# A change to a kernel

A Trainium2 kernel in Tile. Each change is traced through the code before it is run; then its result is given, and at the end why.

## The inputs

From the reference program:

~~~python
D_MODEL = 1024
BATCH = 1
SEQ = 256
DEPTH = 2
D_MIX = D_MODEL
D_RG = D_MIX // 2
RG_BLOCKS = 8
RG_BLOCK_W = D_RG // RG_BLOCKS
CONV_W = 4
RG_C = 8.0
GLA_HEADS = 4
GLA_VD = D_MIX - D_RG
GLA_KD = GLA_VD // 2
GLA_DK = GLA_KD // GLA_HEADS
GLA_DV = GLA_VD // GLA_HEADS
GLA_RANK = 16
GLA_TAU = 16.0
GLA_CHUNK = 64
D_IN = 2 * D_RG + 2 * GLA_KD + 2 * GLA_VD + GLA_RANK
D_FF = 2816
N_EXPERTS = 8
TOP_K = 2
N_DENSE = (DEPTH + 1) // 2
N_MOE = DEPTH // 2
EPS = 1e-6
kernel_name = "hybrid_rglru_gla_moe_adaln_trunk"
_drawn_inputs = setup_inputs
def setup_inputs(seed: int = 0) -> dict:
    key = jax.random.key(seed)
    ks = jax.random.split(key, 32)
    def nrm(k, shape, scale):
        return scale * jax.random.normal(k, shape, jnp.float32)
    a0 = jax.random.uniform(ks[13], (DEPTH, D_RG), jnp.float32, 0.9, 0.999)
    a_root = a0 ** (1.0 / RG_C)
    rg_lambda = jnp.log(a_root) - jnp.log1p(-a_root)
    return {
        "x": nrm(ks[0], (BATCH, SEQ, D_MODEL), 1.0),
        "c": nrm(ks[1], (BATCH, D_MODEL), 1.0),
        "ada_w": nrm(ks[2], (DEPTH, D_MODEL, 6 * D_MODEL), 0.5 * D_MODEL ** -0.5),
        "ada_b": nrm(ks[3], (DEPTH, 6 * D_MODEL), 0.01),
        "norm_mix_g": 1.0 + nrm(ks[4], (DEPTH, D_MODEL), 0.05),
        "norm_ffn_g": 1.0 + nrm(ks[5], (DEPTH, D_MODEL), 0.05),
        "w_in": nrm(ks[6], (DEPTH, D_MODEL, D_IN), D_MODEL ** -0.5),
        "rg_conv_w": nrm(ks[7], (DEPTH, CONV_W, D_RG), CONV_W ** -0.5),
        "rg_conv_b": nrm(ks[8], (DEPTH, D_RG), 0.01),
        "rg_wa": nrm(ks[9], (DEPTH, RG_BLOCKS, RG_BLOCK_W, RG_BLOCK_W), RG_BLOCK_W ** -0.5),
        "rg_ba": nrm(ks[10], (DEPTH, D_RG), 0.01),
        "rg_wx": nrm(ks[11], (DEPTH, RG_BLOCKS, RG_BLOCK_W, RG_BLOCK_W), RG_BLOCK_W ** -0.5),
        "rg_bx": nrm(ks[12], (DEPTH, D_RG), 0.01),
        "rg_lambda": rg_lambda,
        "gla_wg2": nrm(ks[14], (DEPTH, GLA_RANK, GLA_KD), GLA_RANK ** -0.5),
        "gla_bg": nrm(ks[15], (DEPTH, GLA_KD), 0.1),
        "gla_norm_g": 1.0 + nrm(ks[16], (DEPTH, GLA_DV), 0.05),
        "w_out": nrm(ks[17], (DEPTH, D_MIX, D_MODEL), D_MIX ** -0.5),
        "ffn_w1": nrm(ks[18], (N_DENSE, D_MODEL, D_FF), D_MODEL ** -0.5),
        "ffn_w3": nrm(ks[19], (N_DENSE, D_MODEL, D_FF), D_MODEL ** -0.5),
        "ffn_w2": nrm(ks[20], (N_DENSE, D_FF, D_MODEL), D_FF ** -0.5),
        "router_w": nrm(ks[21], (N_MOE, D_MODEL, N_EXPERTS), D_MODEL ** -0.5),
        "moe_w1": nrm(ks[22], (N_MOE, N_EXPERTS, D_MODEL, D_FF), D_MODEL ** -0.5),
        "moe_w3": nrm(ks[23], (N_MOE, N_EXPERTS, D_MODEL, D_FF), D_MODEL ** -0.5),
        "moe_w2": nrm(ks[24], (N_MOE, N_EXPERTS, D_FF, D_MODEL), D_FF ** -0.5),
        "final_g": 1.0 + nrm(ks[25], (D_MODEL,), 0.05),
    }
def setup_inputs(seed=0):
    import zlib
    import numpy as np
    out = dict(_drawn_inputs(seed))
    spreads = {}
    factors = {'rg_conv_b': 4.403, 'rg_ba': 64.0, 'rg_bx': 44.518, 'gla_bg': 3.915, 'gla_norm_g': 3.926}
    for name, (base, spread) in spreads.items():
        noise = np.random.default_rng([zlib.crc32(name.encode()), seed]).standard_normal(out[name].shape)
        drawn = base * np.exp(spread * noise) if base else spread * noise
        out[name] = __import__('jax').numpy.asarray(drawn.astype(out[name].dtype))
    for name, factor in factors.items():
        out[name] = (out[name] * factor).astype(out[name].dtype)
    return out
~~~

## The kernel

This version passes the check below. Parts that the changes do not touch are left out, as marked.

~~~python
from contextlib import ExitStack
import concourse.bass as bass
import concourse.tile as tile
from concourse import mybir
from concourse._compat import with_exitstack
from concourse.masks import make_identity
F32 = mybir.dt.float32
F32R = mybir.dt.float32r
BF16 = mybir.dt.bfloat16
I32 = mybir.dt.int32
AF = mybir.ActivationFunctionType
ALU = mybir.AluOpType
AX = mybir.AxisListType
PSUM = bass.MemoryType.PSUM
P = 128
H = 64
SEQ, D, DEPTH = 256, 1024, 2
NT = SEQ // P
KD = D // P
DFF = 2816
KF = DFF // P
NE = 8
# ... lines 23 to 30 stand in the diff
X_AT = 0
# ... lines 32 to 40 stand in the diff
    off = 0
    for name, n in (
        ("nmg", 16), ("nfg", 16), ("cT", 8), ("convw", 32), ("convb", 8), ("ba", 8),
        ("bx", 8), ("lam", 8), ("bg", 4), ("glag", 2), ("rw", 64), ("ab", 96),
    ):
        _COLS[name] = (off, n)
        off += n
    return off
NCOLS = _plan_cols()
@with_exitstack
def trunk(
    ctx: ExitStack,
# ... lines 53 to 63 left out
    f1: bass.AP,
    f3: bass.AP,
    f2: bass.AP,
    m1: bass.AP,
    m3: bass.AP,
    m2: bass.AP,
    fg: bass.AP,
    out: bass.AP,
):
    nc = tc.nc
    pe, dve, act, pool = nc.tensor, nc.vector, nc.scalar, nc.gpsimd
# ... lines 75 to 82 stand in the diff
    banks = [front.enter_context(tc.tile_pool(name="psa", bufs=4, space=PSUM))]
    uid = [0]
    def nm(s):
        uid[0] += 1
        return f"{s}{uid[0]}"
    def pa():
        return banks[0].tile([P, 512], F32, tag="a", name=nm("pa"))
    def pb():
        return psb.tile([P, 512], F32, tag="b", name=nm("pb"))
    def pm():
        return psm.tile([P, 512], F32, tag="m", name=nm("pm"))
    def const(shape, dt, name, pl=cst):
        return pl.tile(shape, dt, tag=name, name=name)
    BANKS = (pm, pm, pa, pa)
    pools = [rawp]
    once = []
    last_load = []
    def slot():
        if once:
            pl = once.pop(0)
        else:
            pl = pools.pop(0)
            pools.append(pl)
        if callable(pl):
            return pl()
        return pl.tile([P, 2048], F32, tag="raw", name=nm("raw"))
    def load(ap):
        t = slot()
        last_load[:] = [nc.sync.dma_start(t[:], ap)]
        return t
    def split(src, n=1024):
        hi = splp.tile([P, 1024], F32R, tag="whi", name=nm("whi"))
        lo = splp.tile([P, 1024], F32R, tag="wlo", name=nm("wlo"))
        with ExitStack() as order:
            if holds:
                for i in holds.pop(0):
                    order.enter_context(tc.issue_after(i.ins))
            act.activation(hi[:, :n], src, AF.Copy)
            dve.tensor_tensor(lo[:, :n], src, hi[:, :n].bitcast(F32), op=ALU.subtract)
        return hi, lo
    holds = []
    def hold(*plan):
        holds[:] = [behind for n, *behind in plan for _ in range(n)]
    def mm3(ps, l_hi, l_lo, r_hi, r_lo, first, last):
        pe.matmul(ps, l_hi, r_hi, start=first, stop=False)
        pe.matmul(ps, l_hi, r_lo, start=False, stop=False)
        return pe.matmul(ps, l_lo, r_hi, start=False, stop=last)
    cv = const([P, NCOLS], F32, "cv")
    act.dma_start(cv[:], cols)
    xs = const([P, NT, D], F32, "xs")
# ... lines 133 to 143 left out
    cs = const([P, KD], F32, "cs")
    act.activation(cs[:], col("cT", 0, 8), AF.Silu)
    cact = const([P, KD, 32], F32, "cact", pre)
    dve.tensor_copy(cact[:], cs[:].unsqueeze(2).to_broadcast([P, KD, 32]))
# ... lines 148 to 175 left out
    pool.affine_select(cmf[:], cmf[:], pattern=[[1, P]], compare_op=ALU.is_ge, fill=0.0,
                       base=0, channel_multiplier=-1)
# ... lines 178 to 180 left out
    def transpose(o, i):
        return pe.transpose(o, i, ident[:i.shape[0], :i.shape[0]])
    gate_m = const([P, D], F32, "gate_m", pre)
    gate_f = const([P, D], F32, "gate_f")
# ... lines 185 to 188 left out
    def ada(layer, kind, on_dve=True, bank=pb):
        n = ("sh_m", "sc_m", "gt_m", "sh_f", "sc_f", "gt_f").index(kind)
        is_gate = kind[:2] == "gt"
        acc = pre.tile([P, D], F32, tag="acc", name=nm("acc"))
# ... lines 193 to 200 left out
        if not on_dve:
            ps = bank()
# ... lines 203 to 217 left out
        if is_gate:
# ... lines 219 to 221 left out
            dst = gate_m if kind == "gt_m" else gate_f
# ... lines 223 to 229 left out
        else:
            r = P
            if on_dve:
                r = 64
                ps = pm()
# ... lines 235 to 239 left out
            tp = pm()
            for b in range(4):
                transpose(tp[:, b * P:b * P + r], row[:r, b * P:(b + 1) * P])
            tv = tp[:].rearrange("p (b i h c) -> p c i h b", i=2, h=2, c=32)[:, 0]
# ... lines 244 to 256 left out
        queue.extend([g, 4] for g in slices)
    def left():
        return sum(n for _, n in queue)
# ... lines 260 to 262 left out
        for _ in range(n):
# ... lines 264 to 283 left out
    def norm(kind, layer, h_hi, h_lo, alone=False):
        turned = []
# ... lines 286 to 299 left out
        def modulate():
            a, b = mod["sc_" + kind, layer], mod["sh_" + kind, layer]
            marks = []
            for j in range(4):
                tv = turned[j][:].rearrange("p (k t) -> p k t", k=2)
                h = pre.tile([P, 2, SEQ], F32, tag="h32", name=nm("h32"), bufs=2)
                for kk in range(2):
                    k = 2 * j + kk
                    ai = act.activation(h[:, kk, :], tv[:, kk, :], AF.Identity, bias=b[:, k:k + 1],
                                        scale=a[:, k:k + 1])
                o = slice(2 * j, 2 * j + 2)
                dve.tensor_copy(h_hi[:, o, :], h[:])
                di = dve.tensor_tensor(h_lo[:, o, :], h[:], h_hi[:, o, :].bitcast(F32), op=ALU.subtract)
# ... lines 313 to 322 left out
    def stationary_pair(ps, unit, h_hi, h_lo):
        parts = [split(unit[:, 0:1024]), split(unit[:, 1024:2048])]
        pv = ps.rearrange("p (b t) -> p b t", b=2)
        for b in range(2):
            for k in range(KD):
                hi, lo = parts[k // 4]
# ... lines 329 to 334 left out
    def residual(units, l_hi, l_lo, gate, block, n_fill=0, keep=0):
        acc = [[pb(), pb()], [pa(), pa()]]
        n = 2 * len(units)
        def add(k0, parts, t, c):
            for i, (hi, lo) in enumerate(parts):
                k = k0 + i
                last = mm3(acc[t][c][:], l_hi[:, k, t * P:(t + 1) * P], l_lo[:, k, t * P:(t + 1) * P],
                           hi[:, c * 512:(c + 1) * 512], lo[:, c * 512:(c + 1) * 512], k == 0, k == n - 1)
            return last
# ... lines 344 to 353 left out
        parts = parts_of(len(units) - 2) + parts_of(len(units) - 1)
# ... lines 355 to 363 left out
    def mixer(layer, fills, h_hi, h_lo, after_norm, next_block):
        with (tc.tile_pool(name=f"mix{layer}", bufs=1) as mp,
              tc.tile_pool(name=f"mid{layer}", bufs=1, side="right", reuse_waits="tile") as md):
# ... lines 367 to 465 left out
            tp = pm()
            tv = tp[:].rearrange("p (t b c) -> p t b c", t=2, b=2)
# ... lines 468 to 486 left out
            def natural(u0, dst, func):
                ps = [pa(), pa()]
                for i in range(2):
                    w = load_fill(win[layer, u0 + i], fills[u0 + i])
                    for j in range(2):
                        hi, lo = split(w[:, j * 1024:(j + 1) * 1024])
# ... lines 493 to 501 left out
            vg = cst.tile([P, NT, D], F32, tag="xn", name=nm("vg"))
# ... lines 503 to 521 left out
            for i in range(2):
                ps = pa()
# ... lines 524 to 560 left out
            for b in range(2):
                tp = pm()
                tv = tp[:].rearrange("p (h t) -> p h t", h=2)
# ... lines 564 to 572 left out
    def dense(layer, per_unit, h_hi, h_lo, next_block):
        fill(AT_DENSE)
        with tc.tile_pool(name="ffn", bufs=1) as fp:
            a_hi = fp.tile([P, KF, SEQ], F32R, tag="a_hi", name="a_hi")
            a_lo = fp.tile([P, KF, SEQ], F32R, tag="a_lo", name="a_lo")
            for u in range(11):
                p1, p3 = pa(), pa()
# ... lines 580 to 588 left out
            last = residual([f2[i] for i in range(11)], a_hi, a_lo, gate_f, next_block(), n_fill=1, keep=LATE_ADA)
# ... lines 590 to 592 left out
    def router_set():
        layer = DEPTH - 1
        A, B = mod["sc_f", layer], mod["sh_f", layer]
# ... lines 596 to 605 left out
    def router_block():
        rwa, lb = ready["rwa"], ready["lb"]
        l = const([P, NT, NE], F32, "l")
        xT = cst.tile([P, KD, SEQ], F32, tag="xn", name="xT")
# ... lines 610 to 612 left out
        def block(t, c):
# ... lines 614 to 617 left out
            tp = pm()
            tv = tp[:].rearrange("p (k s) -> p k s", k=4)
# ... lines 620 to 634 left out
    def experts():
        A, B = mod["sc_f", DEPTH - 1], mod["sh_f", DEPTH - 1]
        l, rss = ready["l"], ready["rss"]
        front.close()
        banks[:] = [ctx.enter_context(tc.tile_pool(name=n, bufs=b, space=PSUM, reuse_waits="tile"))
                    for n, b in (("psi", 3), ("pso", 1))]
        ep = ctx.enter_context(tc.tile_pool(name="moe", bufs=1, reuse_waits="tile"))
        def et(shape, name, dt=F32, bufs=1):
            return ep.tile(shape, dt, tag=name, name=nm(name), bufs=bufs)
        more = ctx.enter_context(tc.tile_pool(name="more", bufs=MORE, side="right", reuse_waits="tile"))
        first = ctx.enter_context(ExitStack())
        ahead = first.enter_context(tc.tile_pool(name="ahead", bufs=AHEAD, side="right", reuse_waits="tile"))
        once.extend([ahead] * AHEAD + [more] * MORE + [rawp] * RAW_BUFS)
        once.append(lambda: cst.tile([P, 2048], F32, tag="xn", name=nm("raw")))
        once.append(lambda: et([P, 2048], "big"))
        pools[:] = [more] * MORE + [rawp] * RAW_BUFS
        t_hi, t_lo = et([P, NT, D], "t_hi", F32R), et([P, NT, D], "t_lo", F32R)
        tri8 = et([P, NE, NE], "tri8")
        pool.memset(tri8[:], 1.0)
        pool.affine_select(tri8[:], tri8[:], pattern=[[1, NE], [-1, NE]], compare_op=ALU.is_gt, fill=0.0,
                           base=0, channel_multiplier=0)
        gt_, eq_ = et([P, NT, NE, NE], "gt_"), et([P, NT, NE, NE], "eq_")
        le = l[:].unsqueeze(3).to_broadcast([P, NT, NE, NE])
        lj = l[:].unsqueeze(2).to_broadcast([P, NT, NE, NE])
        dve.tensor_tensor(eq_[:], lj, le, op=ALU.is_equal)
        dve.tensor_tensor(eq_[:], eq_[:], tri8[:].unsqueeze(1).to_broadcast([P, NT, NE, NE]), op=ALU.mult)
        dve.tensor_tensor(gt_[:], lj, le, op=ALU.is_gt)
        dve.tensor_tensor(gt_[:], gt_[:], eq_[:], op=ALU.add)
        rank = et([P, NT, NE], "rank")
        dve.tensor_reduce(rank[:], gt_[:], axis=AX.X, op=ALU.add)
        sel = et([P, NT, NE], "sel")
        dve.tensor_scalar(sel[:], rank[:], 2.0, None, op0=ALU.is_lt)
        selb = et([P, NT, NE], "selb", BF16)
        dve.tensor_copy(selb[:], sel[:])
        mx = et([P, NT], "mx")
        dve.tensor_reduce(mx[:], l[:], axis=AX.X, op=ALU.max)
        gates = et([P, NT, NE], "gates")
        dve.tensor_tensor(gates[:], l[:], mx[:].unsqueeze(2).to_broadcast([P, NT, NE]), op=ALU.subtract)
        expd = act.activation(gates[:], gates[:], AF.Exp)
        dve.tensor_tensor(gates[:], gates[:], sel[:], op=ALU.mult)
        den = et([P, NT], "den")
        dve.tensor_reduce(den[:], gates[:], axis=AX.X, op=ALU.add)
        dve.reciprocal(den[:], den[:])
        dve.tensor_tensor(gates[:], gates[:], den[:].unsqueeze(2).to_broadcast([P, NT, NE]), op=ALU.mult)
        tri, oneb = et([P, P], "tri", BF16), et([P, P], "oneb", BF16)
        pool.memset(tri[:], 1.0)
        pool.affine_select(tri[:], tri[:], pattern=[[1, P]], compare_op=ALU.is_gt, fill=0.0,
                           base=0, channel_multiplier=-1)
        pool.memset(oneb[:], 1.0)
        pp = pm()
# ... lines 685 to 688 left out
        pos = et([P, NT, NE], "pos")
        dve.scalar_tensor_tensor(pos[:], pv, 1.0, sel[:], op0=ALU.add, op1=ALU.mult)
        iota_i = et([P, 2, P], "h32", I32, bufs=2)[:, 0, :]
        pool.iota(iota_i, pattern=[[1, P]], base=1, channel_multiplier=0)
        iota = et([P, P], "iota")
        dve.tensor_copy(iota[:], iota_i)
        def turned(oh, dt):
            tp = pm()
            tv = tp[:, :SEQ].rearrange("p (t s) -> p t s", t=NT)
            for t in range(NT):
                transpose(tv[:, t, :], oh[:, t, :].bitcast(F32))
            o = et([P, NT, P], "oht", dt, bufs=4)
            act.activation(o[:], tv, AF.Copy)
            return o
        idx_i = et([P, NE], "idx_i", I32)
# ... lines 704 to 712 stand in the diff
            o = et([P, NE], name)
            m, eq = placed["m"], placed["eq"]
            dve.tensor_tensor(eq[:], m[:], src.unsqueeze(1).to_broadcast(sq), op=ALU.mult)
            dve.tensor_reduce(o[:], eq[:], axis=AX.X, op=ALU.add)
            return o
        def place():
            cnt_ps = pm()
            for t in range(NT):
                pe.matmul(cnt_ps[:, :NE], oneb[:], selb[:, t, :], start=(t == 0), stop=(t == NT - 1))
            cnt, key = et([P, NE], "cnt"), et([P, NE], "key")
            act.activation(cnt[:], cnt_ps[:, :NE], AF.Copy)
            pool.tensor_scalar(key[:], cnt[:], float(NE), None, op0=ALU.mult)
            pool.tensor_tensor(key[:], key[:], idx[:], op=ALU.subtract)
            pool.memset(key[:, 0:1], 2.0 * SEQ * NE)
            kj, ke = key[:].unsqueeze(1).to_broadcast(sq), key[:].unsqueeze(2).to_broadcast(sq)
            m, eq = (ep.tile(sq, F32, tag=n_, name=nm(n_)) for n_ in ("pm_", "pe_"))
            def summed(v):
                for n_ in (4, 2, 1):
                    pool.tensor_tensor(v[:, :, :n_], v[:, :, :n_], v[:, :, n_:2 * n_], op=ALU.add)
                return v[:, :, 0]
            pool.tensor_tensor(m[:], kj, ke, op=ALU.subtract)
            pool.tensor_scalar(m[:], m[:], 0.0, 1.0, op0=ALU.max, op1=ALU.min)
            rank = summed(m)
            pool.tensor_tensor(eq[:], rank.unsqueeze(1).to_broadcast(sq), idx[:].unsqueeze(2).to_broadcast(sq),
                               op=ALU.subtract)
            pool.tensor_tensor(eq[:], eq[:], eq[:], op=ALU.mult)
            pool.tensor_scalar(eq[:], eq[:], 1.0, -1.0, op0=ALU.min, op1=ALU.mult)
            pool.tensor_scalar(m[:], eq[:], 1.0, None, op0=ALU.add)
            pool.tensor_tensor(eq[:], m[:], idx[:].unsqueeze(1).to_broadcast(sq), op=ALU.mult)
            number_i = et([P, NE], "number_i", I32)
            pool.tensor_copy(number_i[:], summed(eq))
            placed.update(m=m, eq=eq, cnt=cnt, number=number_i)
        def place_rest():
            for name, src in (("pos", pos), ("gates", gates)):
                placed[name] = [by_place(src[:, t, :], f"{name}_p{t}") for t in range(NT)]
            over_f = by_place(placed["cnt"][:], "over_f")
            dve.tensor_tensor(over_f[:], over_f[:], cap[:], op=ALU.is_gt)
            over = et([P, NE + 1], "over", I32)
            dve.tensor_copy(over[:, :NE], over_f[:])
            most = et([P, 1], "most")
            dve.tensor_reduce(most[:], over_f[:], axis=AX.X, op=ALU.max)
            dve.tensor_copy(over[:, NE:], most[:])
            past = et([P, NT, NE], "past")
            for t in range(NT):
                dve.tensor_tensor(past[:, t, :], placed["pos"][t][:], cap[:], op=ALU.subtract)
            placed.update(past=past, over=over)
        def of_place(w_, p, u):
            if p and p not in ids:
                with tc.issue_after(last_load[0].ins):
                    ids[p] = nc.values_load(placed["number"][0:1, p:p + 1], engines=(mybir.EngineType.SP,),
                                            min_val=0, max_val=NE - 1)
# ... lines 764 to 792 stand in the diff
                    dve.tensor_scalar(r32[:], rss[t][:], 32.0, None, op0=ALU.mult)
                    with ExitStack() as order:
                        if t == NT - 1:
                            order.enter_context(tc.issue_after(ready["xT"].ins))
                            order.enter_context(tc.issue_after(ohi.ins))
                        act.activation(t_hi[:, t, :], xs[:, t, :], AF.Copy, scale=r32[:])
# ... lines 799 to 982 stand in the diff
                for i in range(2):
# ... lines 984 to 990 stand in the diff
        def steps(p):
            for c in range(6):
                a = inner(p, c)
                def rest_of(c=c, a=a):
# ... lines 995 to 1001 stand in the diff
                    if c == 5 and not wide_place(p) and (p - WIDE) % 2 and p + 1 < NE:
                        prepare(tuple(range(p + 1, min(p + 3, NE))))
                yield rest_of
            acc = None
# ... lines 1006 to 1011 stand in the diff
                            last_gain()
                yield rest_of
        def all_steps(places):
            for p in places:
                yield from steps(p)
        prepare((0,))
        streams = [all_steps(range(WIDE)), all_steps(range(WIDE, NE))]
        left_over = None
        for i in map(int, TURNS):
            rest_of = next(streams[i])
            if left_over:
                left_over()
            left_over = rest_of
        left_over()
        fgt = aa["fgt"]
        fin = et([P, NT, D], "big")
        def last_norm():
            for t in range(NT):
                for c in range(2):
                    square(t, c)
                rs = rms(t)
# ... lines 1033 to 1101 stand in the diff
        return norm(kind, layer, *hs[kind, layer], alone)
    hs = {}
    put(ada(0, "sh_m", *ON[7]), ada(0, "sc_m", *ON[7]))
    fill(X_AT)
    nc.sync.dma_start(xs[:], x.rearrange("(b p) d -> p b d", p=P))
    block, modulate = fresh("m", 0, True)
    for t in range(NT):
        for c in range(2):
            block(t, c)
    rest()
    modulate()
# ... lines 1113 to 1120 left out
def _layouts(np, a):
# ... lines 1122 to 1125 left out
    def k_units(w, cols):
        w = w.reshape(KD, P, -1, 256)
# ... lines 1128 to 1133 left out
    cols = np.concatenate([
# ... lines 1135 to 1137 left out
        a["router_w"][0].reshape(KD, P, NE).transpose(1, 0, 2).reshape(P, KD * NE),
# ... lines 1139 to 1151 left out
    return {
        "x": f(a["x"].reshape(SEQ, D)),
        "cols": f(cols),
        "ada_w": f(a["ada_w"].reshape(DEPTH, 4, 2, P, 6, D).transpose(0, 4, 1, 3, 2, 5).reshape(DEPTH, 6, 4, P, 2 * D)),
        "ada_b": f(a["ada_b"]),
        "win": np.stack([win_units(w) for w in a["w_in"]]),
        "winf": f(a["w_in"][:, :, 2560:].reshape(DEPTH, KD, P, 16).transpose(0, 2, 1, 3).reshape(DEPTH, P, P)),
# ... lines 1159 to 1165 left out
        "m1": np.stack([moe_units(w) for w in a["moe_w1"][0]]),
        "m3": np.stack([moe_units(w) for w in a["moe_w3"][0]]),
# ... lines 1168 to 1170 left out
def kernel(**inputs):
# ... lines 1172 to 1179 left out
    for name, a in laid.items():
        arrays[f"in_{name}_dram"] = a
        args.append(nc.dram_tensor(f"in_{name}_dram", a.shape, _mybir.dt.from_np(a.dtype), kind="ExternalInput").ap())
    args.append(nc.dram_tensor("out_0_dram", (SEQ, D), F32, kind="ExternalOutput").ap())
# ... lines 1184 to 1187 left out
~~~

## The check

Each version is built for the chip and then run in the instruction-level simulator with its race detector on. The run must end, and the outputs must be finite and agree with the reference within bounds. A version can fail by a data race, a semaphore race, a deadlock, NaN or inf, wrong values, a read of memory that it has not written, or a refusal by the build. The simulator fills memory that was never written with NaN and refuses most reads of bytes that still belong to an earlier tile. Tile gives a tile its slot at its first write; tiles of one tag take their slots in the order in which the code first writes them, while other ready work may be reordered; a deadlock over slots is found when the kernel is built.

## Change 1, to the kernel above

~~~diff
--- before.py
+++ after.py
@@ -23,8 +23,8 @@
 EPS = 1e-6
 TAU = 16.0
 RAW_BUFS = 6
-MORE = 4
-AHEAD = 3
+MORE = 7
+AHEAD = 2
 SPLIT_BUFS = 5
 HOLD_N = {0: (1, 0, 0, 0, 3), "f": (0,), 1: (2, 0, 0, 0, 2)}
 LATE_ADA = 0
@@ -32,9 +32,9 @@
 AT_DENSE = 4
 ON = ((False,), (False,), (True,), (True,), (True,), (True,), (False,), (False,), (False,), (True,))
 FILLS = ((2, 1, 1, 1, 1, 1, 1, 1, 1, 2), (0, 0, 1, 3, 0, 0, 0, 0, 0, 0))
-HOLD_E = (0, 2, 1, 1, 1)
+GROUPS = ((64, 32), (64, 64), (64, 32), (64,), (64,), (64,), (64,), (32,))
+SLOTS = tuple(sum(g) for g in GROUPS)
 WIDE = 3
-Q = 32
 TURNS = "00000" + "110" * 18 + "10" * 4 + "11111"
 _COLS = {}
 def _plan_cols():
@@ -75,8 +75,8 @@
     cst = ctx.enter_context(tc.tile_pool(name="cst", bufs=1))
     wk = ctx.enter_context(tc.tile_pool(name="wk", bufs=2))
     rawp = ctx.enter_context(tc.tile_pool(name="rawp", bufs=RAW_BUFS))
-    splp = ctx.enter_context(tc.tile_pool(name="splp", bufs=SPLIT_BUFS))
     front = ctx.enter_context(ExitStack())
+    splp = front.enter_context(tc.tile_pool(name="splp", bufs=SPLIT_BUFS))
     pre = front.enter_context(tc.tile_pool(name="pre", bufs=1))
     psb = ctx.enter_context(tc.tile_pool(name="psb", bufs=2, space=PSUM))
     psm = ctx.enter_context(tc.tile_pool(name="psm", bufs=2, space=PSUM))
@@ -704,9 +704,8 @@
         pool.iota(idx_i[:], pattern=[[1, NE]], base=0, channel_multiplier=0)
         idx, cap = et([P, NE], "idx"), et([P, NE], "cap")
         pool.tensor_copy(idx[:], idx_i[:])
-        pool.memset(cap[:, :WIDE], float(P))
-        pool.memset(cap[:, WIDE:NE - 1], float(H))
-        pool.memset(cap[:, NE - 1:], float(Q))
+        for p in range(NE):
+            pool.memset(cap[:, p:p + 1], float(SLOTS[p]))
         sq = [P, NE, NE]
         placed, ids = {}, {}
         def by_place(src, name):
@@ -764,29 +763,21 @@
             return w_[0, u] if p == 0 else w_[bass.ds(ids[p], 1), u].rearrange("o p n -> (o p) n")
         def wide_place(p):
             return p < WIDE
-        def slots(p):
-            return P if wide_place(p) else H if p < NE - 1 else Q
         def gate_of(p, t):
             return (gates[:, t, 0:1] if p == 0 else placed["gates"][t][:, p:p + 1])
+        def one_hot(dst, p, t, lo, n):
+            slot_of = pos[:, t, 0:1] if p == 0 else placed["pos"][t][:, p:p + 1]
+            return dve.tensor_scalar(dst, iota[:, lo:lo + n].unsqueeze(1).to_broadcast([P, dst.shape[1], n]), slot_of,
+                                     None, op0=ALU.is_equal)
         xe = {}
         def prepare(places):
-            oh = et([P, NT, 2, P], "oh", F32R)
-            at = {}
-            for i, p in enumerate(places):
-                n = slots(p)
-                lo_ = i * P + (0 if i else P - n)
-                at[p] = lo_, lo_ + n
+            n = sum(SLOTS[p] for p in places)
+            oh = et([P, NT, P], "oh", F32R)
+            at = 0
+            for p in places:
                 for t in range(NT):
-                    slot_of = pos[:, t, 0:1] if p == 0 else placed["pos"][t][:, p:p + 1]
-                    if wide_place(p):
-                        ohi = dve.tensor_scalar(oh[:, t, i, :], iota[:], slot_of, None, op0=ALU.is_equal)
-                    else:
-                        ohi = dve.tensor_scalar(oh[:, t, i, :].rearrange("p (i s) -> p i s", s=n),
-                                                iota[:, :n].unsqueeze(1).to_broadcast([P, P // n, n]), slot_of, None,
-                                                op0=ALU.is_equal)
-            base, end = at[places[0]][0], at[places[-1]][1]
-            n = end - base
-            marks = []
+                    ohi = one_hot(oh[:, t:t + 1, at:at + SLOTS[p]], p, t, 0, SLOTS[p])
+                at += SLOTS[p]
             if places[0] == 0:
                 for t in range(NT):
                     r32 = et([P, 1], f"r32_{t}")
@@ -799,184 +790,118 @@
                         dve.scalar_tensor_tensor(t_lo[:, t, :], xs[:, t, :], r32[:], t_hi[:, t, :].bitcast(F32),
                                                  op0=ALU.mult, op1=ALU.subtract)
                 place()
-            xs_of = {}
             for p in places:
-                if wide_place(p):
-                    xs_of[p] = et([P, KD, P], "x_hi", F32R), et([P, KD, P], "x_lo", F32R)
-                else:
-                    xs_of[p] = et([P, KD, slots(p)], "x_n", bufs=2), None
+                xe[p] = (et([P, KD, SLOTS[p]], "x_w") if wide_place(p) else et([P, KD, SLOTS[p]], "x_n", bufs=2))
             for k in range(0, KD, 2):
                 gp = pm()
                 gv = gp[:, :2 * n].rearrange("p (k s) -> p k s", k=2)
                 for kk in range(2):
                     for i, src in enumerate((t_hi, t_lo)):
                         for t in range(NT):
-                            pe.matmul(gv[:, kk, :], src[:, t, (k + kk) * P:(k + kk + 1) * P],
-                                      oh[:, t].rearrange("p i s -> p (i s)")[:, base:end],
+                            pe.matmul(gv[:, kk, :], src[:, t, (k + kk) * P:(k + kk + 1) * P], oh[:, t, :n],
                                       start=(i + t == 0), stop=(i + t == NT))
+                at = 0
                 for p in places:
-                    r = slice(at[p][0] - base, at[p][1] - base)
-                    x_hi, x_lo = xs_of[p]
-                    dst = et([P, 2, P], "h32", bufs=2)[:] if wide_place(p) else x_hi[:, k:k + 2, :]
                     for kk in range(2):
-                        ai = act.activation(dst[:, kk, :], gv[:, kk, r], AF.Identity,
-                                            bias=B[:, k + kk:k + kk + 1], scale=A[:, k + kk:k + kk + 1])
-                    if not wide_place(p):
-                        continue
-                    dve.tensor_copy(x_hi[:, k:k + 2, :], dst)
-                    di = dve.tensor_tensor(x_lo[:, k:k + 2, :], dst, x_hi[:, k:k + 2, :].bitcast(F32),
-                                           op=ALU.subtract)
-                    marks.append((ai, di))
-            if places[0] == 0:
-                hold((HOLD_E[0],), (HOLD_E[1], expd, ohi), *((n_, *m) for n_, m in zip(HOLD_E[2:], marks)))
-            for i, p in enumerate(places):
-                xe[p] = (*xs_of[p], turned(oh[:, :, i, :], F32R))
-        aa = {}
-        def turn(p, c, a):
+                        act.activation(xe[p][:, k + kk, :], gv[:, kk, at:at + SLOTS[p]], AF.Identity,
+                                       bias=B[:, k + kk:k + kk + 1], scale=A[:, k + kk:k + kk + 1])
+                    at += SLOTS[p]
+        aa, late = {}, []
+        def groups(p):
+            lo = 0
+            for m in GROUPS[p]:
+                yield lo, m, H // m
+                lo += m
+        def spread(p):
+            aa["oht", p] = []
+            for lo, m, _ in groups(p):
+                oh = et([P, NT, P], "ohs", F32R)
+                for t in range(NT):
+                    one_hot(oh[:, t, :].rearrange("p (i s) -> p i s", s=m), p, t, lo, m)
+                aa["oht", p].append(turned(oh, F32R))
+        def turn(p, c, parts):
             n = 4 if c < 5 else 2
-            tp = pm()
-            tv = tp[:].rearrange("p (b s) -> p b s", b=4)
-            for b in range(n):
-                ti = transpose(tv[:, b, :], a[:, b * P:(b + 1) * P])
             o = slice(4 * c, 4 * c + n)
-            if not aa:
+            if "pool" not in aa:
                 first.close()
-                ap_ = ctx.enter_context(tc.tile_pool(name="inner", bufs=1, side="right", reuse_waits="tile"))
-                aa["pool"] = ap_
-            if c == 0 and wide_place(p):
-                for h in ("a_hi", "a_lo"):
-                    aa[h] = aa["pool"].tile([P, KF, P], F32R, tag=h, name=nm(h))
-            if not wide_place(p):
-                m = slots(p)
-                if c == 0:
-                    aa["a_n"] = et([P, KF, m], "big")
+                aa["pool"] = ctx.enter_context(tc.tile_pool(name="inner", bufs=1, side="right", reuse_waits="tile"))
+            if c == 0:
+                shape = [P, KF, SLOTS[p]]
+                aa["a", p] = (aa["pool"].tile(shape, F32, tag="a_w", name=nm("a_w")) if wide_place(p)
+                              else et(shape, "big"))
+            for (lo, m, js), a in zip(groups(p), parts):
+                dst = aa["a", p][:, o, lo:lo + m]
+                tp = pm()
+                tv = tp[:].rearrange("p (b s) -> p b s", b=4)
+                for b in range(n):
+                    ti = transpose(tv[:, b, :], a[:, b * P:(b + 1) * P])
                 g = wk.tile([P, 4, m], F32, tag="s", name=nm("g"))
-                if m == H:
-                    act.activation(g[:, :n, :], tv[:, :n, :H], AF.Silu)
-                    dve.tensor_tensor(aa["a_n"][:, o, :], g[:, :n, :], tv[:, :n, H:], op=ALU.mult)
-                    return
-                both = wk.tile([P, 4, 2, m], F32, tag="s", name=nm("q"))
-                tq = tv.rearrange("p b (i j s) -> p b i j s", i=2, j=2)
-                act.activation(both[:, :n], tq[:, :n, :, 0, :], AF.Copy)
-                dve.tensor_tensor(both[:, :n], both[:, :n], tq[:, :n, :, 1, :], op=ALU.add)
-                ai = act.activation(g[:, :n, :], both[:, :n, 0, :], AF.Silu)
-                di = dve.tensor_tensor(aa["a_n"][:, o, :], g[:, :n, :], both[:, :n, 1, :], op=ALU.mult)
-                aa["late"] = ti, ai, di
-                return
-            a_hi, a_lo = aa["a_hi"], aa["a_lo"]
-            aa["last"] = act.activation(a_hi[:, o, :], tv[:, :n, :], AF.Copy)
-            dve.tensor_tensor(a_lo[:, o, :], tv[:, :n, :], a_hi[:, o, :].bitcast(F32), op=ALU.subtract)
-        def inner_narrow(p, c):
-            x_n = xe[p][0]
-            m = slots(p)
-            js = H // m
-            ps = pa()
+                if js == 1:
+                    ai = act.activation(g[:, :n, :], tv[:, :n, :H], AF.Silu)
+                    di = dve.tensor_tensor(dst, g[:, :n, :], tv[:, :n, H:], op=ALU.mult)
+                else:
+                    both = wk.tile([P, 4, 2, m], F32, tag="s", name=nm("q"))
+                    tq = tv.rearrange("p b (i j s) -> p b i j s", i=2, j=2)
+                    act.activation(both[:, :n], tq[:, :n, :, 0, :], AF.Copy)
+                    dve.tensor_tensor(both[:, :n], both[:, :n], tq[:, :n, :, 1, :], op=ALU.add)
+                    ai = act.activation(g[:, :n, :], both[:, :n, 0, :], AF.Silu)
+                    di = dve.tensor_tensor(dst, g[:, :n, :], both[:, :n, 1, :], op=ALU.mult)
+                late[:] = ti, ai, di
+        def inner(p, c):
+            pss = [pa() for _ in GROUPS[p]]
             n = 512 if c < 5 else 256
             nk = 4 if c < 5 else KD
             for h in range(KD // nk):
-                w1, w3 = (load(of_place(w_, p, 2 * c + h)) for w_ in (m1, m3))
-                for kk in range(nk):
-                    k = nk * h + kk
-                    for i, w in enumerate((w1, w3)):
-                        r = H * i + m * (k % js)
-                        pe.matmul(ps[r:r + m, :n], x_n[:, k, :], w[:, kk * n:(kk + 1) * n],
-                                  start=(k < js), stop=(k >= KD - js))
-            a = wk.tile([P, 512], F32, tag="s", name=nm("s"))
-            act.activation(a[:, :n], ps[:, :n], AF.Copy)
-            return a
-        def inner(e, c):
-            if not wide_place(e):
-                return inner_narrow(e, c)
-            x_hi, x_lo, _ = xe[e]
-            p1, p3 = pa(), pa()
-            if c < 5:
-                n = 512
-                for h in range(2):
-                    for ps, w_ in ((p1, m1), (p3, m3)):
-                        w = load(of_place(w_, e, 2 * c + h))
-                        for j in range(2):
-                            hi, lo = split(w[:, j * 1024:(j + 1) * 1024])
-                            for kk in range(2):
-                                k = 4 * h + 2 * j + kk
-                                mm3(ps[:], x_hi[:, k, :], x_lo[:, k, :], hi[:, kk * 512:(kk + 1) * 512],
-                                    lo[:, kk * 512:(kk + 1) * 512], k == 0, k == KD - 1)
-            else:
-                n = 256
-                for ps, w_ in ((p1, m1), (p3, m3)):
-                    w = load(of_place(w_, e, 10))
-                    for j in range(2):
-                        hi, lo = split(w[:, j * 1024:(j + 1) * 1024])
-                        for kk in range(4):
-                            k = 4 * j + kk
-                            mm3(ps[:, :n], x_hi[:, k, :], x_lo[:, k, :], hi[:, kk * n:(kk + 1) * n],
-                                lo[:, kk * n:(kk + 1) * n], k == 0, k == KD - 1)
-            a = wk.tile([P, 512], F32, tag="s", name=nm("s"))
-            act.activation(a[:, :n], p1[:, :n], AF.Silu)
-            dve.tensor_tensor(a[:, :n], a[:, :n], p3[:, :n], op=ALU.mult)
-            return a
-        def outer(e, units, acc):
-            if not wide_place(e):
-                m = slots(e)
-                js = H // m
-                acc = acc or banks[1].tile([P, 512], F32, tag="o", name=nm("po"))
-                for u in units:
-                    w = load(of_place(m2, e, u))
+                ws = [load(of_place(w_, p, 2 * c + h)) for w_ in (m1, m3)]
+                for kk in range(0, nk, 2):
+                    for (lo, m, js), ps in zip(groups(p), pss):
+                        for k1 in (kk, kk + 1):
+                            k = nk * h + k1
+                            for i, w in enumerate(ws):
+                                r = H * i + m * (k % js)
+                                pe.matmul(ps[r:r + m, :n], xe[p][:, k, lo:lo + m], w[:, k1 * n:(k1 + 1) * n],
+                                          start=(k < js), stop=(k >= KD - js))
+            parts = []
+            for ps in pss:
+                a = wk.tile([P, 512], F32, tag="sw" if wide_place(p) else "sn", name=nm("s"),
+                            bufs=4 if wide_place(p) else 2)
+                act.activation(a[:, :n], ps[:, :n], AF.Copy)
+                parts.append(a)
+            return parts
+        def outer(p, units, accs):
+            accs = accs or ([pb() for _ in GROUPS[p]] if wide_place(p)
+                            else [banks[1].tile([P, 512], F32, tag="o", name=nm("po"))])
+            for u in units:
+                w = load(of_place(m2, p, u))
+                for (lo, m, js), acc in zip(groups(p), accs):
                     for i in range(2):
                         k = 2 * u + i
                         for c in range(2):
                             r = H * c + m * (k % js)
-                            pe.matmul(acc[r:r + m, :], aa["a_n"][:, k, :],
+                            pe.matmul(acc[r:r + m, :], aa["a", p][:, k, lo:lo + m],
                                       w[:, i * 1024 + c * 512:i * 1024 + (c + 1) * 512],
                                       start=(k < js), stop=(k >= KF - js))
-                return acc
-            acc = acc or [pb(), pb()]
-            def add(k, part, c):
-                s = slice(c * 512, (c + 1) * 512)
-                mm3(acc[c][:], aa["a_hi"][:, k, :], aa["a_lo"][:, k, :], part[0][:, s], part[1][:, s],
-                    k == 0, k == KF - 1)
-            for u in units:
-                w = load(of_place(m2, e, u))
-                parts = [split(w[:, i * 1024:(i + 1) * 1024]) for i in range(2)]
-                if u < 10:
-                    for i in range(2):
-                        for c in range(2):
-                            add(2 * u + i, parts[i], c)
-                else:
-                    for c in range(2):
-                        for i in range(2):
-                            add(2 * u + i, parts[i], c)
-            return acc
-        def scatter(e, acc):
-            oht = xe[e][2]
+            return accs
+        def scatter(p, accs):
             ob = cst.tile([P, NT, D], F32R, tag="xn", name=nm("ob"))
-            def parts(i, src, gate):
+            parts = []
+            for i, acc in enumerate(accs):
                 o_hi, o_lo = ob[:, i, 0:512], ob[:, i, 512:1024]
                 o = wk.tile([P, 512], F32, tag="s", name=nm("o"))
-                dve.tensor_tensor(o[:], src, gate, op=ALU.mult)
+                dve.tensor_tensor(o[:], acc[:], aa["gate_n"][:], op=ALU.mult)
                 act.activation(o_hi, o[:], AF.Copy)
                 dve.tensor_tensor(o_lo, o[:], o_hi.bitcast(F32), op=ALU.subtract)
-                return o_hi, o_lo
-            def add(c, t, sp):
-                s = slice(c * 512, (c + 1) * 512)
-                dve.scalar_tensor_tensor(xs[:, t, s], sp[:], gate_of(e, t), xs[:, t, s], op0=ALU.mult, op1=ALU.add)
-            if wide_place(e):
-                for c in range(2):
-                    o_hi, o_lo = parts(c, acc[c][:], gate_f[:, c * 512:(c + 1) * 512])
-                    for t in range(NT):
-                        sp = pm()
-                        pe.matmul(sp[:], oht[:, t, :], o_hi, start=True, stop=False)
-                        pe.matmul(sp[:], oht[:, t, :], o_lo, start=False, stop=True)
-                        add(c, t, sp)
-                return
-            o_hi, o_lo = parts(0, acc[:], aa["gate_n"][:])
+                parts.extend((aa["oht", p][i], o_) for o_ in (o_hi, o_lo))
             for t in range(NT):
-                sp = [b() for b in ((pa, pa) if t and e == NE - 1 else (pm, pm))]
-                for i, o in enumerate((o_hi, o_lo)):
+                sp = [b() for b in ((pa, pa) if t and p == NE - 1 else (pm, pm))]
+                for i, (oht, o) in enumerate(parts):
                     for c in range(2):
                         r = slice(H * c, H * c + H)
-                        pe.matmul(sp[c][:], oht[r, t, :], o[r], start=(i == 0), stop=(i == 1))
+                        pe.matmul(sp[c][:], oht[r, t, :], o[r], start=(i == 0), stop=(i == len(parts) - 1))
                 for c in range(2):
-                    add(c, t, sp[c])
+                    s = slice(c * 512, (c + 1) * 512)
+                    dve.scalar_tensor_tensor(xs[:, t, s], sp[c][:], gate_of(p, t), xs[:, t, s],
+                                             op0=ALU.mult, op1=ALU.add)
         def gate_halves(behind):
             gn = aa["gate_n"] = et([P, 512], "gate_n")
             with tc.issue_after(behind.ins):
@@ -984,7 +909,7 @@
                     r = slice(H * i, H * i + H)
                     act.activation(gn[r], gate_f[r, i * 512:(i + 1) * 512], AF.Copy)
         def last_gain():
-            fgt = aa["pool"].tile([P, NT, D], F32, tag="a_lo", name="fgt")
+            fgt = aa["pool"].tile([P, NT, D], F32, tag="a_w", name="fgt")
             act.dma_start(fgt[:, 0, :], fg.to_broadcast([P, D]))
             act.activation(fgt[:, 1, :], fgt[:, 0, :], AF.Copy, scale=32.0)
             aa["fgt"] = fgt[:, 1, :]
@@ -995,7 +920,7 @@
                     turn(p, c, a)
                     if p == 0 and c == 1:
                         place_rest()
-                        gate_halves(aa["last"])
+                        gate_halves(late[1])
                         prepare((WIDE, WIDE + 1))
                     if c == 5 and wide_place(p) and p + 1 < WIDE:
                         prepare((p + 1,))
@@ -1006,6 +931,8 @@
             for units in ((0, 1, 2, 3), (4, 5, 6, 7), (8, 9, 10)):
                 acc = outer(p, units, acc)
                 def rest_of(u=units[-1], acc=acc):
+                    if u == 7:
+                        spread(p)
                     if u == 10:
                         scatter(p, acc)
                         if p == WIDE - 1:
@@ -1033,69 +960,73 @@
                 dve.scalar_tensor_tensor(fin[:, t, :], xs[:, t, :], rs[:], fgt, op0=ALU.mult, op1=ALU.mult)
                 nc.sync.dma_start(out[t * P:(t + 1) * P, :], fin[:, t, :])
         last_norm()
+        def past_slots(e, begin):
+            oh = et([P, NT, P], "oh")
+            for t in range(NT):
+                dve.tensor_scalar(oh[:, t, :], iota[:], placed["past"][:, t, e:e + 1], -float(begin), op0=ALU.subtract,
+                                  op1=ALU.is_equal)
+            h = et([P, KD, P], "x_w")
+            for q in range(2):
+                gp = pm()
+                gv = gp[:].rearrange("p (k s) -> p k s", k=4)
+                for kk in range(4):
+                    k = 4 * q + kk
+                    for i, src in enumerate((t_hi, t_lo)):
+                        for t in range(NT):
+                            pe.matmul(gv[:, kk, :], src[:, t, k * P:(k + 1) * P].bitcast(F32), oh[:, t, :],
+                                      start=(i + t == 0), stop=(i + t == NT))
+                for kk in range(4):
+                    k = 4 * q + kk
+                    act.activation(h[:, k, :], gv[:, kk, :], AF.Identity, bias=B[:, k:k + 1], scale=A[:, k:k + 1])
+            oht = turned(oh, F32)
+            aT = aa["pool"].tile([P, KF, P], F32, tag="a_w", name=nm("aT"))
+            for c in range(6):
+                n = 512 if c < 5 else 256
+                nk = 4 if c < 5 else 8
+                p1, p3 = pa(), pa()
+                for hh in range(KD // nk):
+                    for ps, w_ in ((p1, m1), (p3, m3)):
+                        w = load(of_place(w_, e, 2 * c + hh))
+                        for kk in range(nk):
+                            k = nk * hh + kk
+                            pe.matmul(ps[:, :n], h[:, k, :], w[:, kk * n:(kk + 1) * n],
+                                      start=(k == 0), stop=(k == KD - 1))
+                a = wk.tile([P, 512], F32, tag="s", name=nm("s"))
+                act.activation(a[:, :n], p1[:, :n], AF.Silu)
+                dve.tensor_tensor(a[:, :n], a[:, :n], p3[:, :n], op=ALU.mult)
+                nb = n // P
+                tp = pm()
+                tv = tp[:].rearrange("p (b s) -> p b s", b=4)
+                for b in range(nb):
+                    transpose(tv[:, b, :], a[:, b * P:(b + 1) * P])
+                act.activation(aT[:, 4 * c:4 * c + nb, :], tv[:, :nb, :], AF.Copy)
+            acc = [pb(), pb()]
+            for u in range(11):
+                w = load(of_place(m2, e, u))
+                for i in range(2):
+                    k = 2 * u + i
+                    for c in range(2):
+                        pe.matmul(acc[c][:], aT[:, k, :], w[:, i * 1024 + c * 512:i * 1024 + (c + 1) * 512],
+                                  start=(k == 0), stop=(k == KF - 1))
+            for c in range(2):
+                s = slice(c * 512, (c + 1) * 512)
+                o = wk.tile([P, 512], F32, tag="s", name=nm("oo"))
+                dve.tensor_tensor(o[:], acc[c][:], gate_f[:, s], op=ALU.mult)
+                for t in range(NT):
+                    sp = pm()
+                    pe.matmul(sp[:], oht[:, t, :], o[:], start=True, stop=True)
+                    dve.scalar_tensor_tensor(xs[:, t, s], sp[:], gate_of(e, t), xs[:, t, s],
+                                             op0=ALU.mult, op1=ALU.add)
         with ExitStack() as order:
-            for i in (*aa["late"], last_load[0]):
+            for i in (*late, last_load[0]):
                 order.enter_context(tc.issue_after(i.ins))
             flag = nc.values_load(placed["over"][0:1, NE:NE + 1], min_val=0, max_val=1)
         with tc.If(flag > 0):
             for e in range(NE):
                 mine = nc.values_load(placed["over"][0:1, e:e + 1], min_val=0, max_val=1)
                 with tc.If(mine > 0):
-                    oh = et([P, NT, P], "oh")
-                    for t in range(NT):
-                        dve.tensor_scalar(oh[:, t, :], iota[:], placed["past"][:, t, e:e + 1], None, op0=ALU.is_equal)
-                    h = et([P, KD, P], "x_hi")
-                    for q in range(2):
-                        gp = pm()
-                        gv = gp[:].rearrange("p (k s) -> p k s", k=4)
-                        for kk in range(4):
-                            k = 4 * q + kk
-                            for i, src in enumerate((t_hi, t_lo)):
-                                for t in range(NT):
-                                    pe.matmul(gv[:, kk, :], src[:, t, k * P:(k + 1) * P].bitcast(F32), oh[:, t, :],
-                                              start=(i + t == 0), stop=(i + t == NT))
-                        for kk in range(4):
-                            k = 4 * q + kk
-                            act.activation(h[:, k, :], gv[:, kk, :], AF.Identity, bias=B[:, k:k + 1], scale=A[:, k:k + 1])
-                    oht = turned(oh, F32)
-                    aT = aa["pool"].tile([P, KF, P], F32, tag="a_hi", name=nm("aT"))
-                    for c in range(6):
-                        n = 512 if c < 5 else 256
-                        nk = 4 if c < 5 else 8
-                        p1, p3 = pa(), pa()
-                        for hh in range(KD // nk):
-                            for ps, w_ in ((p1, m1), (p3, m3)):
-                                w = load(of_place(w_, e, 2 * c + hh))
-                                for kk in range(nk):
-                                    k = nk * hh + kk
-                                    pe.matmul(ps[:, :n], h[:, k, :], w[:, kk * n:(kk + 1) * n],
-                                              start=(k == 0), stop=(k == KD - 1))
-                        a = wk.tile([P, 512], F32, tag="s", name=nm("s"))
-                        act.activation(a[:, :n], p1[:, :n], AF.Silu)
-                        dve.tensor_tensor(a[:, :n], a[:, :n], p3[:, :n], op=ALU.mult)
-                        nb = n // P
-                        tp = pm()
-                        tv = tp[:].rearrange("p (b s) -> p b s", b=4)
-                        for b in range(nb):
-                            transpose(tv[:, b, :], a[:, b * P:(b + 1) * P])
-                        act.activation(aT[:, 4 * c:4 * c + nb, :], tv[:, :nb, :], AF.Copy)
-                    acc = [pb(), pb()]
-                    for u in range(11):
-                        w = load(of_place(m2, e, u))
-                        for i in range(2):
-                            k = 2 * u + i
-                            for c in range(2):
-                                pe.matmul(acc[c][:], aT[:, k, :], w[:, i * 1024 + c * 512:i * 1024 + (c + 1) * 512],
-                                          start=(k == 0), stop=(k == KF - 1))
-                    for c in range(2):
-                        s = slice(c * 512, (c + 1) * 512)
-                        o = wk.tile([P, 512], F32, tag="s", name=nm("oo"))
-                        dve.tensor_tensor(o[:], acc[c][:], gate_f[:, s], op=ALU.mult)
-                        for t in range(NT):
-                            sp = pm()
-                            pe.matmul(sp[:], oht[:, t, :], o[:], start=True, stop=True)
-                            dve.scalar_tensor_tensor(xs[:, t, s], sp[:], gate_of(e, t), xs[:, t, s],
-                                                     op0=ALU.mult, op1=ALU.add)
+                    for begin in range(0, (SEQ if e < WIDE else 2 * SEQ // e) - SLOTS[e], P):
+                        past_slots(e, begin)
             last_norm()
     def fresh(kind, layer, alone=False):
         hs[kind, layer] = wide("wide_hi"), wide("wide_lo")
~~~

### Trace

1. The diff, in order.
   - Constants: MORE 4 to 7, AHEAD 3 to 2; HOLD_E and Q give way to GROUPS and SLOTS.
   - `splp` moves into `front`; `cap` is set per place from SLOTS.
   - `one_hot` is new. `prepare` drops the hi/lo split and uses tags `oh`, `x_w`, `x_n` and PSUM `pm`.
   - `spread` is new (tags `ohs`, `oht`). `turn` keeps its activations in tag `a_w` of pool `inner`, or in `big`.
   - `inner`, `outer` and `scatter` run per group (`pa`, `pb`, `pso`, wk tags `sw`/`sn`).
   - `last_gain` moves `fgt` from tag `a_lo` to `a_w`. `steps` calls `spread` and `late[1]`.
   - The overflow body becomes `past_slots`, with `h` in `x_w` and `aT` in `a_w`; it is looped over `begin`.

2. SLOTS are 96, 128, 96, 64, 64, 64, 64, 32. `prepare((0,))` has n=96, so `gp[:, :2 * n]` is 192 columns. `prepare((3,4))` and `prepare((5,6))` have n=128 and 256 columns, and `(7,)` has n=32. Each fits the 512 columns of a bank. `oh[:, t, :n]` covers exactly the columns `one_hot` wrote, `at` running 0, 64, 128 for a pair. The unwritten columns 96 to 127 at p=0 are not read.

3. Does `inner` write every row it later copies? For m=64, js=1 and r is 0 for m1, 64 for m3. For m=32, js=2 and r runs 0, 32, 64, 96 with k parity. At k=0 and k=1 `start=(k < js)` opens each quadrant, and k=6, 7 close it. The Trainium skill's PSUM page makes groups in different quadrants of one bank independent, so the starts do not clear one another. All 128 rows are written before `act.activation(a[:, :n], ps[:, :n], AF.Copy)`.

4. In `turn`, the transposed columns 0 to 63 are m1 rows and 64 to 127 are m3 rows. For m=32 one of the two partial sums is copied and the other added to it before Silu. Each VectorE instruction has at most one PSUM tensor input. `dst` is `aa["a", p][:, o, lo:lo + m]`; o runs 0:4, 4:8, up to 20:22, so `outer` finds all 22 blocks written.

5. `outer` uses KF=22: k=0 (and 1 for js=2) start, k=21 (and 20) stop. `scatter` contracts rows 0 to 63 or 64 to 127 with the one-hot that `spread` repeats P/m times, so the m=32 partials add up. `gate_n` has the matching halves. It is written at p=0, c=1, before any scatter. `late[1]` is set by `turn` just before `gate_halves`.

6. Do the rotating buffers run short? `inner` of a wide place takes two of three `pa` banks and evacuates both in the same call. `sw` holds two steps of two parts, which is its 4 buffers. PSUM pools total 2+2+3+1 = 8 banks. `oht` has 4 buffers: two for a wide place and one for a narrow place fit. `spread` runs in the rest of unit 7 and `scatter` in the rest of unit 10, so the tiles exist first. These close.

7. Is the raw-slot list safe? `once` gives 2 + 7 + 6 slots, then `xn` as load 16 and `big` as load 17. Inner steps of place 0 load four each up to c=4, so load 17 falls in c=4, before narrow place 3 writes `big`. `first.close()` runs in turn(0, 0), after eight loads, when both `ahead` slots have been handed out. `splp` is released by `front.close()`, and no `split` call remains after it. These close.

8. Space: in the expert phase `splp` frees 40960 bytes, while MORE/AHEAD add 16384 on the right and `sw`/`sn` add 12288. That phase shrinks. The front phase grows by 12288 bytes from `wk`; its total cannot be formed because the mixer lines are left out.

9. Now tag `a_w`. The pool is `tile_pool(name="inner", bufs=1, ...)`, and no user passes `bufs`, so it has one slot. First users are the wide activations of p=0, 1, 2. Each is read by its own `outer` before the next place's turn c=0, so the slot passes along properly. After scatter of p=2, `last_gain` takes the slot for `fgt` (2048 of the 2816 elements) and keeps `aa["fgt"] = fgt[:, 1, :]`.

10. Who reads `fgt`, and when? `last_norm` reads it in `dve.scalar_tensor_tensor(fin[:, t, :], xs[:, t, :], rs[:], fgt, ...)`. It is called twice: once before the flag is read, and again as the last statement under `with tc.If(flag > 0):`. Between the calls `past_slots` executes `aT = aa["pool"].tile([P, KF, P], F32, tag="a_w", ...)` and writes it at c=0 with `act.activation(aT[:, 4 * c:4 * c + nb, :], ...)`.

11. Does some line separate the two? Formerly `fgt` had tag `a_lo` and `aT` had `a_hi`, so both could be live. Now both want the single slot. A tile's release depends on all its accessors, and `fgt`'s last accessor is the second `last_norm`, later than `aT` in program order. The first write of `aT` needs that release. The second `last_norm` reads `xs`, which `past_slots` updates through matmuls on `aT`, so it cannot move ahead. `fgt` waits for its last read, that read waits for `xs`, `xs` waits for `aT`, and `aT` waits for `fgt`: a closed cycle.

12. Does the flag avoid it? The instructions in the `If` are traced and scheduled at build whatever the flag's value, so untaken overflow does not help. The loop over `begin` is nonempty: 0 and 128 for e=0, 0 for e=7 (73-32=41). `past_slots` is therefore traced.

13. Other reuses there: `x_w` is last read by place 2, `oh` by the last `prepare`, and `fin` in `big` meets no other `big` tile in `past_slots`. They close.

14. Weighing: arithmetic and quadrants trace clean, and front space is only an unformed sum. The `a_w` cycle is certain on every schedule and met while the kernel is built. The forecast is a deadlock over the slot. Had the slot been handed over regardless, the second `last_norm` would read `aT`'s bytes, a less likely form of the same fault.

Verdict before the run: it deadlocks (chance of passing: 5 in 100).

### Result

The version deadlocked.

~~~text
DeadlockException: Deadlock detected!
Tile aT1323_8102 (needed by I-8050, BassTileConditionalBlock from kernel.py::1027) is waiting for a slot of tag 'a_w' of pool 'inner' (bufs=1); all of that tag's slots are held by fgt_7858.
If the tiles on a line above must be live at the same time, raise bufs= for their tag or give some of them another tag.
  line 1115, in kernel: with _tile.TileContext(nc, schedule_with_timeline_sim=True) as tc:
~~~

## Trying a fix

Steps 9 to 12 found this: `aT1323_8102` waits for tag 'a_w' of pool 'inner' (bufs=1), held by `fgt_7858`, which the second `last_norm` still reads. `fgt` needs its own tag, costing 8192 bytes; a separate `aT` would cost 11264.

~~~diff
--- before.py
+++ after.py
@@ -910,5 +910,5 @@
                     act.activation(gn[r], gate_f[r, i * 512:(i + 1) * 512], AF.Copy)
         def last_gain():
-            fgt = aa["pool"].tile([P, NT, D], F32, tag="a_w", name="fgt")
+            fgt = aa["pool"].tile([P, NT, D], F32, tag="fgt", name="fgt")
             act.dma_start(fgt[:, 0, :], fg.to_broadcast([P, D]))
             act.activation(fgt[:, 1, :], fgt[:, 0, :], AF.Copy, scale=32.0)
~~~

`aT` then follows only the wide activations, whose readers precede it, so the cycle opens. Pool `inner` grows from 11264 to 19456 bytes, still below the former 22528 of `a_hi` and `a_lo`. It outgrows the 16384 bytes of `ahead` by 3072, which the freed 40960 bytes of `splp` should cover. The main risk is a fault that the deadlock hid, in values or in another tag; the trace found none. Chance of passing: 84 in 100.

The patched version passed the check.

The run confirms that a separate tag opens the cycle; it does not test the change on inputs or schedules beyond the check, and the patched version was not run on a chip. The patch cures the fault and keeps the change, for 8192 more bytes per partition. "`aT` then follows only the wide activations" is too narrow: a later `aT` also follows earlier ones. Giving `aT` its own tag is another place to mend.

## Why change 1 failed

A slot is released after all accessors of its tile, and a conditional block is scheduled as one unit. The last reader of the tile that has the slot must therefore be able to run before the block that needs the slot for another tile. By the diff's line numbers, the block at line 1027 in the message is the inner `with tc.If(mine > 0):`, which writes `aT`. The last reader of `fgt` stands after that block, in the outer `with tc.If(flag > 0):`, and needs the `xs` that the inner block updates. Before the change, the tags `a_lo` and `a_hi` gave the two tiles one slot each.

On a chip. The build stops while the instructions are being ordered, so no program exists and nothing reaches a chip.

The trace in hindsight. The forecast was right. Steps 9 to 12 decided it.

Step 8 is right in "`sw`/`sn` add 12288" and "The front phase grows by 12288 bytes from `wk`": a [P, 512] F32 tile is 2048 bytes per partition, and 4 `sw` plus 2 `sn` buffers make 6 × 2048 = 12288; the pool's tag `s` also remains, so that figure stands as an addition. The other figures, 5 × 2 × 4096 = 40960 and (9 − 7) × 8192 = 16384, recount correctly.

The front space total rested on left-out lines. The patched version, with the same `wk` and front pools, passed, so for this build that space suffices.

To carry over. When tiles are merged under one tag of a single-slot pool, look for a reader of the older tile that comes after the newer tile's first write, including a second call of a helper at the end of a conditional block.
